# A change to a kernel

A Trainium2 kernel in Tile. Each change is traced through the code before it is run; then its result is given, and at the end why.

## The inputs

From the reference program:

~~~python
D_MODEL = 1024
BATCH = 1
SEQ = 2048
DEPTH = 1
PLE_DIM = 256
EPS = 1e-6
GM_WIDTH = 512
GM_GROUPS = 8
GM_CHUNK = 128
HG_HEADS = 4
HG_KEY = 128
HG_VAL = 128
HG_CHUNK = 64
HG_KW = HG_HEADS * HG_KEY
HG_VW = HG_HEADS * HG_VAL
IN_SPLITS = [GM_WIDTH, GM_WIDTH, HG_KW, HG_KW, HG_VW, HG_VW, D_MODEL, D_MODEL]
IN_COLS = sum(IN_SPLITS)
N_GROUPS = 4
EXP_PER_GROUP = 8
N_EXPERTS = N_GROUPS * EXP_PER_GROUP
TOP_K = 2
D_EXPERT = 512
MOE_BLOCK = 128
kernel_name = "hybrid_gmlp_hgrn2_hmoe_block"
_drawn_inputs = setup_inputs
def setup_inputs(seed: int = 0) -> dict:
    key = jax.random.key(seed)
    ks = jax.random.split(key, 24)
    def nrm(k, shape, scale):
        return jax.random.normal(k, shape, jnp.float32) * scale
    def gain(k, shape):
        return 1.0 + 0.05 * jax.random.normal(k, shape, jnp.float32)
    L = DEPTH
    return {
        "x": nrm(ks[0], (BATCH, SEQ, D_MODEL), 1.0),
        "p": nrm(ks[1], (DEPTH, BATCH, SEQ, PLE_DIM), 1.0),
        "g_mix": gain(ks[2], (L, D_MODEL)),
        "w_in": nrm(ks[3], (L, D_MODEL, IN_COLS), D_MODEL ** -0.5),
        "gm_ln_g": gain(ks[4], (L, GM_WIDTH)),
        "gm_ln_b": nrm(ks[5], (L, GM_WIDTH), 0.02),
        "gm_w_sp": nrm(ks[6], (L, GM_GROUPS, GM_CHUNK, GM_CHUNK), 0.1 * GM_CHUNK ** -0.5),
        "gm_b_sp": gain(ks[7], (L, GM_GROUPS, GM_CHUNK)),
        "w_up_a": nrm(ks[8], (L, GM_WIDTH, D_MODEL), GM_WIDTH ** -0.5),
        "hg_lb_param": gain(ks[9], (L + 1, HG_KW)),
        "hg_norm_g": gain(ks[10], (L, HG_VW)),
        "w_up_b": nrm(ks[11], (L, HG_VW, D_MODEL), HG_VW ** -0.5),
        "w_out": nrm(ks[12], (L, D_MODEL, D_MODEL), D_MODEL ** -0.5),
        "g_ffn": gain(ks[13], (L, D_MODEL)),
        "w_grp": nrm(ks[14], (L, D_MODEL, N_GROUPS), D_MODEL ** -0.5),
        "w_exp": nrm(ks[15], (L, D_MODEL, N_EXPERTS), D_MODEL ** -0.5),
        "w1": nrm(ks[16], (L, N_EXPERTS, D_MODEL, D_EXPERT), D_MODEL ** -0.5),
        "w3": nrm(ks[17], (L, N_EXPERTS, D_MODEL, D_EXPERT), D_MODEL ** -0.5),
        "w2": nrm(ks[18], (L, N_EXPERTS, D_EXPERT, D_MODEL), D_EXPERT ** -0.5),
        "g_ple": gain(ks[19], (L, D_MODEL)),
        "w_pg": nrm(ks[20], (L, D_MODEL, D_MODEL), D_MODEL ** -0.5),
        "w_ple": nrm(ks[21], (L, PLE_DIM, D_MODEL), PLE_DIM ** -0.5),
        "g_final": gain(ks[22], (D_MODEL,)),
    }
def setup_inputs(seed=0):
    import zlib
    import numpy as np
    out = dict(_drawn_inputs(seed))
    spreads = {}
    factors = {'gm_ln_g': 26.176, 'gm_ln_b': 42.9, 'hg_lb_param': 21.832, 'g_ple': 6.708}
    for name, (base, spread) in spreads.items():
        noise = np.random.default_rng([zlib.crc32(name.encode()), seed]).standard_normal(out[name].shape)
        drawn = base * np.exp(spread * noise) if base else spread * noise
        out[name] = __import__('jax').numpy.asarray(drawn.astype(out[name].dtype))
    for name, factor in factors.items():
        out[name] = (out[name] * factor).astype(out[name].dtype)
    return out
~~~

## The kernel

This version passes the check below. Parts that the changes do not touch are left out, as marked.

~~~python
from contextlib import ExitStack
import concourse.bass as bass
import concourse.tile as tile
from concourse import mybir
from concourse._compat import with_exitstack
from concourse.masks import make_identity
F32 = mybir.dt.float32
F32R = mybir.dt.float32r
BF16 = mybir.dt.bfloat16
I32 = mybir.dt.int32
U32 = mybir.dt.uint32
U8 = mybir.dt.uint8
AF = mybir.ActivationFunctionType
OP = mybir.AluOpType
# ... lines 15 to 18 left out
NOSYNC = mybir.DependencyInfo(mybir.DependencyClass.NoSync, mybir.DependencyReason.DATA)
PSUM = bass.MemoryType.PSUM
DRAM = bass.MemoryType.DRAM
T = 2048
D = 1024
KT = D // 128
NT = T // 128
TB = 512
NB = T // TB
MB = TB // 128
GW = 512
HW = 512
NH = 4
PLE = 256
NG = 4
EPG = 8
NE = 32
DE = 512
EPS = 1e-6
BIG = 1e30
GB = 7
RB = 3
UB = 30
SPL = 5
W2B = 8
HGRN = "forget0 R query0 R decay0 og0 R og20 forget1 R att0 query1 state0 decay1 og1 read0 R og21 forget2 R R R norm0 att1 query2 decay2 og2 state1 forget3 read1 R norm1 att2 og22 og3 query3 R state2 decay3 R G og23 att3 G read2 G state3 norm2 G read3 norm3"
BEGIN = "P0 h2 l2 P1"
GAPS = "h2 P0 l2", "P1"
# ... lines 47 to 53 stand in the diff
XB = 6
PB = 5
SB = 3
STEPS = "load+30 product+00 add+20 r add+21 r turn+20 product+01 sigmoid-11 squares+20 squares+21 mult-11 r plus-11 r squares-10 squares-11 sigmoid+00 hi+20 hi+21 r r r lo+20 r lo+21 r r mult+00 r plus+00 r store-20"
LAST1 = "product+00 product+01 product+02 sigmoid-11 r r r r r r r r r r r r store-20 mult-11 plus-11 squares-10 squares-11 scale-10 store-10 sigmoid+00 mult+00 plus+00 sigmoid+01 mult+01 plus+01"
LAST2 = "squares-10 gain-10 some-11 part-10 sigmoid-12 mult-12 plus-12 some-12 root-10 ends-10"
PGE = 3
FIRST = "load+00 W3 load+10 load+20 w0 w1 P0 w2 P1 w3 P2 w4 P3 w5 P4 P5 sig P6 add+00 add+01 turn+00 hi+00 lo+00 hi+01 lo+01 P7 w6 w7 product+00 add+10 add+11 turn+10 squares+00 squares+01 squares+10 squares+11 add+20 add+21 both hi+10 lo+10 hi+11 lo+11 product+01 turn+20 sigmoid+00 hi+20 lo+20 hi+21 lo+21 mult+00 plus+00 squares+20 squares+21 load+30 gfin"
POOLG = 3
FILL = "HHHHEFFFFFFFFF"
def bcast_rows(ap, n, parts=128):
    return bass.AP(tensor=ap.tensor, offset=ap.offset, ap=[[0, parts], [1, n]])
def token_rows(vec, tv, pgrp):
    vec.tensor_single_scalar(tv, tv, 1, op=OP.arith_shift_right)
    vec.tensor_scalar(tv, tv, 4.0, pgrp, op0=OP.mult, op1=OP.add)
@with_exitstack
def tile_hybrid_block(ctx: ExitStack, tc: tile.TileContext, a, out):
    nc = tc.nc
    vec, act, pool, pe = nc.vector, nc.scalar, nc.gpsimd, nc.tensor
    x = a["x"][0]
    p_in = a["p"][0, 0]
    w_in = a["w_in"][0]
    out_r = out[0]
    const = ctx.enter_context(tc.tile_pool(name="const", bufs=1))
    dram = ctx.enter_context(tc.tile_pool(name="dram", bufs=1, space=DRAM))
# ... lines 79 to 82 left out
    x1_d = [dram.tile([128, D], F32, name=f"x1_d{m}") for m in range(NT)]
    ps_a = ctx.enter_context(tc.tile_pool(name="ps_a", bufs=4, space=PSUM))
    ps_b = ctx.enter_context(tc.tile_pool(name="ps_b", bufs=4, space=PSUM))
    def mm():
        return ps_a.tile([128, 512], F32, name="pa")
# ... lines 88 to 99 left out
    junk = const.tile([128, 512], BF16, name="junk")
# ... lines 101 to 108 left out
    def rsqrt(y, v, tmp, on_pool=False):
        vec.tensor_scalar(y.bitcast(I32), v.bitcast(I32), -0.5, 1597463007.0, op0=OP.mult, op1=OP.add)
        for _ in range(3):
            if on_pool:
                pool.tensor_tensor(tmp, y, y, op=OP.mult)
                pool.tensor_tensor(tmp, tmp, v, op=OP.mult)
                pool.tensor_scalar(tmp, tmp, -0.5, 1.5, op0=OP.mult, op1=OP.add)
# ... lines 116 to 119 left out
            vec.scalar_tensor_tensor(y, tmp, 1.5, y, op0=OP.add, op1=OP.mult)
    def rms_scale(ss, n, pl, on_pool=False):
# ... lines 122 to 124 left out
        vec.tensor_tensor(tot, ss[:, :, 0], ss[:, :, 1], op=OP.add)
        vec.tensor_scalar(tot, tot, 1.0 / D, EPS, op0=OP.mult, op1=OP.add)
        rsqrt(rs, tot, tmp, on_pool)
        return rs
    with ExitStack() as fin, ExitStack() as route_ctx, ExitStack() as moe_ctx:
        mix_ctx = ExitStack()
        t2 = fin.enter_context(tc.tile_pool(name="t2", bufs=1))
        wple = t2.tile([128, 2, D], F32, name="wple")
        pT = t2.tile([128, 2, TB], F32, name="pT")
        pq = route_ctx.enter_context(tc.tile_pool(name="pq", bufs=1))
        mr = route_ctx.enter_context(tc.tile_pool(name="mr", bufs=1))
        rt = route_ctx.enter_context(tc.tile_pool(name="rt", bufs=1))
        sm = route_ctx.enter_context(tc.tile_pool(name="sm", bufs=2))
        wx = route_ctx.enter_context(tc.tile_pool(name="wx", bufs=8))
        r13 = [fin.enter_context(tc.tile_pool(name="r13a", bufs=4, side="right", reuse_waits="tile"))]
        gran = mix_ctx.enter_context(tc.tile_pool(name="gran", bufs=GB, side="right"))
        wraw = mix_ctx.enter_context(tc.tile_pool(name="wraw", bufs=RB, side="right"))
        mc = mix_ctx.enter_context(tc.tile_pool(name="mc", bufs=1, side="right"))
        wk = mix_ctx.enter_context(tc.tile_pool(name="wk", bufs=UB, side="right"))
        C = {}
        def u(name, dt=F32):
            return wk.tile([128, TB], dt, name=name, tag="u")
        def mcols(name, src, n):
# ... lines 148 to 158 stand in the diff
            if POOLG <= n < POOLG + 3:
                k = min(KT - 1, 2 * (n - POOLG) + 1)
                after(whi, C["h"][k][0])
                after(wlo, C["h"][k][1])
            return hi, lo
        def split(src):
            hi = u("hi", F32R)
            act.activation(hi, src, AF.Copy)
            lo = u("lo", F32R)
            vec.tensor_tensor(lo, src, hi.bitcast(F32), op=OP.subtract)
            return hi, lo
        def fm(w, c0, xs):
            n_k = w.shape[0] // 128
            wv = w.rearrange("(h k p) c -> h p k c", p=128, k=4)
            ps = mm()
            for kh in range(n_k // 4):
                hi, lo = wgran(wv[kh][:, :, c0:c0 + 128], 4, 128)
                for k4 in range(4):
                    k = 4 * kh + k4
                    xhi, xlo = xs[k]
                    pe.matmul(ps, hi[:, k4], xhi, start=k == 0, stop=False)
                    pe.matmul(ps, hi[:, k4], xlo, start=False, stop=False)
                    pe.matmul(ps, lo[:, k4], xhi, start=False, stop=k == n_k - 1)
# ... lines 182 to 203 stand in the diff
            C["hng"] = mcols("hng", a["hg_norm_g"][0], NH)
            lbp = [mcols(f"lbp{i}", a["hg_lb_param"][i], NH) for i in range(2)]
            lbm = mc.tile([128, NH], F32, name="lbm")
            after(vec.tensor_tensor(lbm, lbp[0], lbp[1], op=OP.max), C["h"][-1][1])
            for i in range(2):
                vec.tensor_tensor(lbp[i], lbp[i], lbm, op=OP.subtract)
                act.activation(lbp[i], lbp[i], AF.Exp)
            vec.tensor_tensor(lbm, lbp[0], lbp[1], op=OP.add)
            vec.reciprocal(lbm, lbm)
            C["lb"] = lb = mc.tile([128, NH], F32, name="lb")
            vec.tensor_tensor(lb, lbp[0], lbm, op=OP.mult)
            C["oml"] = oml = mc.tile([128, NH], F32, name="oml")
            vec.tensor_scalar(oml, lb, -1.0, 1.0, op0=OP.mult, op1=OP.add)
            C["moml"] = moml = mc.tile([128, NH], F32, name="moml")
            vec.tensor_scalar(moml, oml, -1.0, None, op0=OP.mult)
            ones = mc.tile([128, 128], F32, name="ones")
            vec.memset(ones, 1.0 / 128.0)
            C["ones"] = mc.tile([128, 128], F32R, name="onesr")
            vec.tensor_copy(C["ones"], ones)
            C["cmask"] = cmask = mc.tile([128, TB], F32, name="cmask")
            vec.memset(cmask, 1.0)
# ... lines 225 to 236 left out
            C["S0"] = [[mc.tile([128, 128], F32, name=f"S0_{h}_{i}") for i in range(2)] for h in range(NH)]
            for h in range(NH):
                vec.memset(C["S0"][h][0], 0.0)
        def setup_gmlp():
# ... lines 241 to 261 left out
            for j in range(4):
                for g in range(2):
                    c0 = (2 * j + g) * 64
                    pe.matmul(pt[64 * g:64 * g + 64, j * 128:(j + 1) * 128], lnb[:, c0:c0 + 64],
                              wspT[:, 2 * j + g], start=True, stop=True)
            vec.tensor_tensor(gmB, pt.rearrange("p (j t) -> p j t", j=4), bsp, op=OP.add)
        def setup_route():
            C["gffn"] = gffn = mr.tile([128, D], F32, name="gffn")
            after(nc.sync.dma_start(gffn, bcast_rows(a["g_ffn"][0], D)), C["gran"])
# ... lines 271 to 273 left out
            for w, c0, c1 in ((a["w_grp"][0], 0, NG), (a["w_exp"][0], NG, NG + NE)):
                nc.sync.dma_start(wrf[:, :, c0:c1], w.rearrange("(k p) c -> p k c", p=128))
# ... lines 276 to 286 left out
            C["before"] = before = mr.tile([128, 128], BF16, name="before")
# ... lines 288 to 310 left out
        def load_x(b):
            xs = []
            ss = sm.tile([128, MB, 2], F32, name="ss")
            for m in range(MB):
                r0 = b * TB + m * 128
                hs = []
                for c in range(2):
                    xt = wx.tile([128, TB], F32, name="xt", tag="xt")
                    nc.sync.dma_start(xt, x[r0:r0 + 128, 512 * c:512 * c + 512])
                    act.activation(junk, xt, AF.Square, accum_out=ss[:, m, c:c + 1])
                    hs.append(xt)
                xs.append(hs)
            parts = [((0, 1), rms_scale(ss[:, 0:2], 2, sm)), ((2, 3), rms_scale(ss[:, 2:4], 2, sm))] if b == 0 else \
                [(range(MB), rms_scale(ss, MB, sm))]
            for c in range(2):
                for ms, rs in parts:
                    for m in ms:
                        vec.tensor_scalar(xs[m][c], xs[m][c], rs[:, m - ms[0]:m - ms[0] + 1], None, op0=OP.mult)
            return xs
        def build_h(xs):
            h = []
            for k in range(KT):
                pt = px()
                for m in range(MB):
                    pe.transpose(pt[:, m * 128:(m + 1) * 128], xs[m][k // 4][:, (k % 4) * 128:(k % 4) * 128 + 128],
# ... lines 336 to 338 left out
                hi, lo = t[:, 2 * (k % 2)], t[:, 2 * (k % 2) + 1]
                c0 = act.activation(hi, pt, AF.Copy, scale=gmix[:, k:k + 1])
                c1 = vec.scalar_tensor_tensor(lo, pt, gmix[:, k:k + 1], hi.bitcast(F32), op0=OP.mult, op1=OP.subtract)
                h.append((hi, lo))
                C.setdefault("h", []).append((c0, c1))
            return h
        class Head:
            def __init__(self, b, h, it, h_t):
                self.b, self.h, self.it, self.h_t = b, h, it, h_t
                self.hs = slice(h * 128, (h + 1) * 128)
            def col(self, n):
                return C[n][:, self.h:self.h + 1]
            def forget(self):
                ps = fm(w_in, 1536 + 128 * self.h, self.h_t)
                self.sf = u("sf")
                act.activation(self.sf, ps, AF.Sigmoid)
            def query(self):
                ps = fm(w_in, 1024 + 128 * self.h, self.h_t)
                self.qs = u("qs")
                act.activation(self.qs, ps, AF.Sigmoid)
                vec.tensor_tensor(self.qs, ps, self.qs, op=OP.mult)
            def og(self):
                self.pg = fm(w_in, 2560 + 128 * self.h, self.h_t)
            def og2(self):
                self.so = u("so")
                act.activation(self.so, self.pg, AF.Sigmoid)
            def decay(self):
# ... lines 366 to 368 left out
                vec.tensor_scalar(kk, kk, self.col("moml"), self.col("oml"), op0=OP.mult, op1=OP.add)
                bb = u("bb")
                vec.tensor_tensor_scan(bb, C["cmask"], lf, 0.0, OP.mult, OP.add)
# ... lines 372 to 383 left out
            def att(self):
                pa = px().rearrange("p (m t) -> p m t", m=4)
                for m in range(MB):
                    ms = slice(m * 128, (m + 1) * 128)
                    pe.matmul(pa[:, m, :], self.en[:, ms], self.z[:, ms], start=True, stop=True)
                pk = px()
                for m in range(MB):
                    ms = slice(m * 128, (m + 1) * 128)
                    pe.transpose(pk[:, ms], self.te[:, ms], ident)
                self.kt = u("kt")
                act.activation(self.kt, pk, AF.Copy)
                self.am = C["attm"][self.h % 2]
                vec.copy_predicated(self.am, C["amask"], pa)
            def state(self):
                self.Ss = [C["S0"][self.h][self.b % 2]]
                pd = [px().rearrange("p (m v) -> p m v", m=4) for _ in range(2)]
                for c in range(8):
                    m, r0 = c // 2, (c % 2) * 64
                    pe.matmul(pd[c % 2][:, m], self.kt[r0:r0 + 64, m * 128:(m + 1) * 128],
                              self.it[m][r0:r0 + 64, self.hs], start=True, stop=True)
                sg = [u("sg").rearrange("p (c v) -> p c v", c=4) for _ in range(2)]
                for c in range(8):
                    dst = sg[c // 4][:, c % 4] if c < 7 else C["S0"][self.h][(self.b + 1) % 2]
                    vec.scalar_tensor_tensor(dst, self.Ss[c], self.eb[:, c * 64 + 63:c * 64 + 64], pd[c % 2][:, c // 2],
                                             op0=OP.mult, op1=OP.add)
                    self.Ss.append(dst)
            def read(self):
                self.po = px()
                for m in range(MB):
                    o = self.po[:, m * 128:(m + 1) * 128]
                    pe.matmul(o, self.it[m][:, self.hs], self.am[:, m], start=m == 0, stop=False, skip_group_check=True)
                    for c in range(2):
                        pe.matmul(o[:, 64 * c:64 * c + 64], self.Ss[2 * m + c],
                                  self.z[:, 128 * m + 64 * c:128 * m + 64 * c + 64],
                                  start=False, stop=m == MB - 1 and c == 1, skip_group_check=True)
                self.oq = u("oq")
                act.activation(self.oq, self.po, AF.Square)
                self.sq = split(self.oq)
            def norm(self):
                pm = px()
                for i, part in enumerate(self.sq):
                    pe.matmul(pm, C["ones"], part, start=i == 0, stop=i == 1)
                rr = self.oq
                act.activation(rr, pm, AF.Ln, bias=eps)
                act.activation(rr, rr, AF.Exp, scale=-0.5)
                vec.tensor_tensor(rr, self.po, rr, op=OP.mult)
                vec.scalar_tensor_tensor(rr, rr, self.col("hng"), self.so, op0=OP.mult, op1=OP.mult)
# ... lines 431 to 442 stand in the diff
                t = u("ut")
                act.activation(t, ps, AF.Gelu_apprx_tanh)
                ut.append(t)
                yield
            mv = sm.tile([128, MB, 2], F32, name="mv")
            for m in range(MB):
                st = sm.tile([128, 6], F32, name="st")
                vec.bn_stats(st, vt[m])
                vec.bn_aggr(mv[:, m], st)
            vr = sm.tile([128, MB], F32, name="vr")
            vy = sm.tile([128, MB], F32, name="vy")
            vtmp = sm.tile([128, MB], F32, name="vtmp")
            vec.tensor_scalar(vr, mv[:, :, 1], EPS, None, op0=OP.add)
            rsqrt(vy, vr, vtmp)
            for m in range(MB):
                vec.tensor_scalar(vt[m], vt[m], mv[:, m, 0:1], vy[:, m:m + 1], op0=OP.subtract, op1=OP.mult)
            for j in range(4):
                ps = px()
                for m in range(MB):
                    for g in range(2):
                        c0 = (2 * j + g) * 64
                        pe.matmul(ps[64 * g:64 * g + 64, m * 128:(m + 1) * 128], vt[m][:, c0:c0 + 64],
                                  C["wspT"][:, 2 * j + g], start=True, stop=True)
                t1 = u("t1")
                vec.scalar_tensor_tensor(t1.rearrange("p (m t) -> p m t", t=128),
                                         ps.rearrange("p (m t) -> p m t", t=128), C["lng"][:, j:j + 1],
                                         C["gmB"][:, j:j + 1, :].to_broadcast([128, MB, 128]),
                                         op0=OP.mult, op1=OP.add)
                vec.tensor_tensor(t1, t1, ut[j], op=OP.mult)
                ya.append(split(t1))
            yield
        def gated(w_up, gate0, j, h_t, y):
            ps = fm(w_in, gate0 + 128 * j, h_t)
            s = u("sgate")
            act.activation(s, ps, AF.Sigmoid)
            ps = fm(w_up, 128 * j, y)
            vec.tensor_tensor(s, ps, s, op=OP.mult)
            return s
        scat = []
        def ple_rows(m4, raw):
            nc.sync.dma_start(raw, p_in[m4 * TB:m4 * TB + TB].rearrange("(m p) c -> p m c", p=128))
        def ple_turn(raw, to):
            for k in range(2):
                pp = px()
                for m in range(MB):
                    pe.transpose(pp[:, m * 128:(m + 1) * 128], raw[:, m, k * 128:(k + 1) * 128], ident)
                vec.tensor_copy(to[:, k], pp)
        def ple_tile(m, turned, o, cols=range(2)):
            for c in cols:
                cs = slice(512 * c, 512 * c + 512)
                ps = mm()
                for k in range(2):
                    pe.matmul(ps, turned[:, k, m * 128:(m + 1) * 128], wple[:, k, cs], start=k == 0, stop=k == 1)
                act.activation(o[:, cs], ps, AF.Copy)
        def load_x1(b):
            x1 = []
            for m in range(MB):
                r0 = b * TB + m * 128
                hs = []
                for c in range(2):
                    xr = wx.tile([128, TB], F32, name="x1l", tag="xt") if b + 1 == NB else u("x1")
                    nc.sync.dma_start(xr, x[r0:r0 + 128, 512 * c:512 * c + 512])
                    hs.append(xr)
# ... lines 506 to 522 stand in the diff
                pe.transpose(pt[:, m * 128:(m + 1) * 128], x1[m][k // 4][:, (k % 4) * 128:(k % 4) * 128 + 128], ident)
            g = C["gcol"][:, k:k + 1]
            hi = new("hi", F32R)
            act.activation(hi, pt, AF.Copy, scale=g)
            lo = new("lo", F32R)
            vec.scalar_tensor_tensor(lo, pt, g, hi.bitcast(F32), op0=OP.mult, op1=OP.subtract)
            return hi, lo
        def logits(pl, k, part):
            hi, lo = part
            if k == 0:
                pe.matmul(pl[:100], C["wr"][:, k], hi, start=True, stop=False)
            pe.matmul(pl[:36], C["wr"][:, k, 0:36], lo, start=False, stop=False)
            if k:
                pe.matmul(pl[:100], C["wr"][:, k], hi, start=False, stop=k == KT - 1)
        def router(b, x1, ss, pl, k0, new, new_h):
            pl = pl or mm()
            part = None
            for k in range(k0, KT):
                last, part = part, column(k, x1, new)
                if last:
                    logits(pl, k - 1, last)
                if k == KT - 2:
                    rs = rms_scale(ss, MB, sm)
                if k < KT - 1:
                    yield
            logits(pl, KT - 1, part)
            lt = new("lt")
            act.activation(lt[:100], pl[:100], AF.Copy)
            yield
# ... lines 552 to 554 left out
            yield from route(b, pt, rs)
            for m in range(MB):
                mt = b * MB + m
                hx = new_h()
                for c in range(2):
                    for P in range(2):
                        cs = slice(256 * P, 256 * P + 256)
                        jk = lambda t: t.rearrange("p (j k) -> p j k", k=KT)
                        vec.scalar_tensor_tensor(hx[c][:, cs].rearrange("p (k j) -> p j k", k=KT), jk(x1[m][c][:, cs]),
                                                 rs[:, m:m + 1], jk(C["gffn"][:, 512 * c:512 * c + 512][:, cs]),
                                                 op0=OP.mult, op1=OP.mult)
                    (nc.sync if b + 1 == NB else pool).dma_start(
                        h2_d[mt * 512:(mt + 1) * 512].rearrange("(t P) c -> t P c", P=4)[:, 2 * c:2 * c + 2],
                        hx[c].rearrange("p (P f) -> p P f", P=2))
                yield
        def route(b, pt, rs):
            L = rt.tile([128, MB, 36], F32, name="L")
            act.activation(L, pt[:, :, 0:36], AF.Copy)
            vec.tensor_tensor(L, L, pt[:, :, 64:100], op=OP.add)
# ... lines 574 to 585 left out
            vec.tensor_tensor(ep.rearrange("p m (g e) -> p m g e", g=NG),
                              L[:, :, NG:].rearrange("p m (g e) -> p m g e", g=NG),
                              gq[:, :, :, None].to_broadcast([128, MB, NG, EPG]), op=OP.add)
# ... lines 589 to 600 left out
            vec.tensor_tensor(ab, oh[:, :, 0], oh[:, :, 1], op=OP.add)
            yield
            pr = px().rearrange("p (m c) -> p m c", m=MB)
            for m in range(MB):
                pe.matmul(pr[:, m, 0:NE], C["before"], ab[:, m], start=True, stop=False)
                for mm in range(m):
                    pe.matmul(pr[:, m, 0:NE], C["onesb"], ab[:, mm], start=False, stop=False)
# ... lines 608 to 611 left out
            for j in range(2):
                vec.tensor_reduce(rk[:, :, j], oh[:, :, j], axis=AX.X, op=OP.add)
            ad = rt.tile([128, MB, 2], I32, name="ad")
            vec.scalar_tensor_tensor(ad, rk, float(NE), ef, op0=OP.mult, op1=OP.add)
# ... lines 616 to 623 left out
            for m in range(MB):
                vec.tensor_tensor(C["acc"], C["acc"], ab[:, m], op=OP.add)
# ... lines 626 to 630 left out
            vec.tensor_reduce(pg, ge, axis=AX.X, op=OP.add)
# ... lines 632 to 637 left out
            vec.tensor_scalar(er, ed, 1.0, None, op0=OP.add)
            vec.reciprocal(er, er)
            gs = slice(b * MB, (b + 1) * MB)
# ... lines 641 to 643 left out
            yield
        def u_pair():
            return [u("hx") for _ in range(2)]
# ... lines 647 to 650 left out
        def load_expert(i):
            e = ORDER[i]
            w13, w2 = [], []
            for t in range(4):
                raw = r13[i % 2].tile([128, 2, 2, 512], F32, name="w13r", tag="w13")
                for n in range(2):
                    w = (a["w1"], a["w3"])[n][0, e].rearrange("(p k) c -> p k c", k=KT)
                    ld = nc.sync.dma_start(raw[:, n], w[:, 2 * t:2 * t + 2])
                    if i:
                        behind_rows(ld)
                w13.extend((raw[:, :, 0], raw[:, :, 1]))
                yield
            for k in range(4):
                w2.append(rw.tile([128, D], F32, name="w2r", tag="w2", bufs=W2B))
                ld = nc.sync.dma_start(w2[k], a["w2"][0, e, 128 * k:128 * k + 128])
                if i:
                    behind_rows(ld)
            yield w13, w2
        loading = load_expert(0)
        xs = load_x(0)
        gmix = mcols("gmix", a["g_mix"][0], KT)
        h_t = build_h(xs)
        pend = None
        for b in range(NB):
# ... lines 675 to 685 stand in the diff
            hd = [Head(b, h, it, h_t) for h in range(NH)]
            for step in HGRN.split():
                if step == "G":
                    if b == 0 and "wspT" not in C:
                        setup_gmlp()
                    next(gm, None)
                elif step == "R":
                    next(ro, None)
                else:
                    getattr(hd[int(step[-1])], step[:-1])()
            for _ in ro:
                pass
            for _ in gm:
                pass
            yb = [d.out for d in hd]
            if b == 0:
                setup_route()
            if b + 1 < NB:
                xs = load_x(b + 1)
            else:
                pturn = {1: pT, 2: pq.tile([128, 2, TB], F32, name="pT2"), 3: pT}
                praw = pq.tile([128, MB, PLE], F32, name="praw")
                after(nc.sync.dma_start(wple, a["w_ple"][0].rearrange("(k p) c -> p k c", p=128)), C["gran"])
                for m4 in range(1, 3):
                    ple_rows(m4, praw)
                    ple_turn(praw, pturn[m4])
                ple_rows(3, praw)
            ma = [gated(a["w_up_a"][0], 3072, j, h_t, ya) for j in range(8)]
            x1 = load_x1(b)
            mg = []
            for j in range(8):
                s = gated(a["w_up_b"][0], 4096, j, h_t, yb)
                vec.tensor_tensor(s, ma[j], s, op=OP.add)
                mg.append(split(s))
            if b + 1 < NB:
# ... lines 721 to 731 stand in the diff
                logits(pl, k, part)
            pend = (b, x1, ss, pl, len(parts))
        last = router(*pend, u, lambda: h_pair())
        for _ in range(EARLY):
            next(last)
        pt = px()
        pe.matmul(pt[:, 0:NE], C["onesb"], C["acc"], start=True, stop=True)
        vec.tensor_copy(counts, pt[0:1, 0:NE])
        code = sm.tile([1, 3, NG], F32, name="code")
        for j, top in enumerate((128.0, 160.0, 192.0)):
            bit = C["bits"][:, j]
            vec.scalar_tensor_tensor(bit, pt[0:1, 0:NE], top, bit, op0=OP.is_gt, op1=OP.mult)
            vec.tensor_reduce(code[:, j], bit.rearrange("o (g i) -> o g i", i=EPG), axis=AX.X, op=OP.add)
        vec.tensor_tensor(code[:, 0], code[:, 0], code[:, 1], op=OP.add)
        vec.tensor_tensor(codes, code[:, 0], code[:, 2], op=OP.add)
        mix_ctx.close()
        xe = moe_ctx.enter_context(tc.tile_pool(name="xe", bufs=1, side="right", reuse_waits="tile"))
        rw = moe_ctx.enter_context(tc.tile_pool(name="rw", bufs=1, side="right", reuse_waits="tile"))
        rh_ctx = ExitStack()
        rh = rh_ctx.enter_context(tc.tile_pool(name="rh", bufs=4, side="right", reuse_waits="tile"))
        pgraw = []
        def load_pg(k2, behind=None):
            t = r13[0].tile([128, 2, D], F32, name="pgraw", tag="w13")
            ld = nc.sync.dma_start(t, a["w_pg"][0, 256 * k2:256 * k2 + 256].rearrange("(k p) c -> p k c", p=128))
            if behind:
                after(ld, behind)
            pgraw.extend((t[:, 0], t[:, 1]))
# ... lines 759 to 772 left out
        def put(y, idx):
            n = D // y.shape[1]
            st = pool.indirect_dma_start(out=y_d.rearrange("r (q c) -> (r q) c", q=n),
                                         out_offset=bass.IndirectOffsetOnAxis(ap=idx, axis=0),
                                         in_=y, in_offset=None, bounds_check=2 * T * n - 1, oob_is_err=False)
            for o in puts:
                tc.declare_no_dep(st.ins, o.ins, reason="rows of other assignments")
            puts.append(st)
        def turn_rows(to, g):
            vec.transpose(to.rearrange("p k (q i) -> p k q i", i=32), g.rearrange("p q (k j) -> p k q j", j=32))
        class Expert:
            def __init__(self, i):
                self.e = ORDER[i]
                self.parts = {}
# ... lines 787 to 798 left out
            def x(self):
                self.xhi = xl.tile([128, KT, 128], F32R, name="xhi", tag="xhi", bufs=2)
                act.activation(self.xhi, self.xr[:, :, 0:128], AF.Copy)
            def y(self):
                self.xlo = xl.tile([128, KT, 128], F32R, name="xlo", tag="xlo", bufs=2)
                vec.tensor_tensor(self.xlo, self.xr[:, :, 0:128], self.xhi.bitcast(F32), op=OP.subtract)
            def raw(self, k):
                return self.w13[k] if k < KT else self.w2[k - KT].rearrange("p (n c) -> p n c", n=2)
            def split(self, name, k):
                return self.kept.get((name, k)) or xe.tile([128, 2, 512], F32R, name=name, tag=name, bufs=SPL)
            def keep(self, ks):
                self.ph = [mm() for _ in range(2)]
                self.kept = {(name, k): self.split(name, k) for k in ks for name in ("ehi", "elo")}
            def hi(self, k):
                t = self.split("ehi", k)
                act.activation(t, self.raw(k), AF.Copy)
                self.parts[k] = t, None
            def lo(self, k):
                hi = self.parts[k][0]
                t = self.split("elo", k)
                vec.tensor_tensor(t, self.raw(k), hi.bitcast(F32), op=OP.subtract)
                self.parts[k] = hi, t
            def P(self, k):
                hi, lo = self.parts.pop(k)
                for w, xp in ((hi, self.xhi), (lo, self.xhi), (hi, self.xlo)):
                    for n in range(2):
                        pe.matmul(self.ph[n], xp[:, k], w[:, n], start=k == 0 and w is hi and xp is self.xhi,
                                  stop=k == KT - 1 and xp is self.xlo)
# ... lines 827 to 834 left out
            def G(self):
                self.ghi = xl.tile([128, 256], F32R, name="ghi", tag="ghi", bufs=1)
                act.activation(self.ghi, self.pt[:, 0:256], AF.Copy)
# ... lines 838 to 840 left out
                act.activation(self.gt, self.pt[:, 256:512], AF.Copy)
            def B(self, k):
                if k == 0:
                    self.py = [px() for _ in range(2)]
                js = slice(128 * (k % 2), 128 * (k % 2) + 128)
                if k < 2:
                    hi, lo = self.parts.pop(KT + k)
                    pairs = [(self.ghi, hi), (self.ghi, lo), (self.glo, hi)]
                else:
                    pairs = [(self.gt, self.raw(KT + k))]
# ... lines 851 to 853 left out
            def Y(self):
                y = xe.tile([128, D], F32, name="y", tag="y", bufs=2)
                for c in range(2):
                    act.activation(y[:, 512 * c:512 * c + 512], self.py[c], AF.Copy)
                put(y, yi[:, self.e:self.e + 1])
            def some(self, s, gaps):
                pa, pt, pz = px(), px(), px()
                for k in range(KT):
                    for q in range(4):
                        pe.matmul(pa[32 * q:32 * q + 32, 0:256], self.xr[:, k, 128 + 32 * s:160 + 32 * s],
                                  self.w13[k][:, :, 128 * q:128 * q + 128], start=k == 0, stop=k == KT - 1,
                                  skip_group_check=True)
# ... lines 866 to 870 left out
                st = xl.tile([128, 128], F32, name="st", tag="sg", bufs=2)
                vec.tensor_copy(st, pt[:, 0:128])
                next(gaps, None)
                for k in range(4):
                    for q in range(4):
                        pe.matmul(pz[32 * q:32 * q + 32, 0:256], st[:, 32 * k:32 * k + 32],
                                  self.w2[k][:, 256 * q:256 * q + 256], start=k == 0, stop=k == 3,
                                  skip_group_check=True)
                yz = xl.tile([128, 256], F32, name="yz", tag="yz", bufs=1)
                act.activation(yz, pz[:, 0:256], AF.Copy)
                put(yz, ym[s][:, self.e:self.e + 1])
            def rest(self):
                e = self.e
                n = nc.values_load(counts[0:1, e:e + 1], min_val=0, max_val=T)
                with tc.For_i(192, n, 128) as r:
# ... lines 886 to 897 left out
                    xt = xe.tile([128, KT, 128], F32, name="xt", tag="y", bufs=2)
                    turn_rows(xt, gx)
                    ph = [mm() for _ in range(2)]
# ... lines 901 to 910 left out
                    py = [px() for _ in range(2)]
# ... lines 912 to 916 left out
                    for c in range(2):
                        act.activation(yr[:, 512 * c:512 * c + 512], py[c], AF.Copy)
                    put(yr, yv)
        def ple():
            for m4 in range(1, NB):
                if m4 == 3:
                    ple_turn(praw, pturn[3])
                for m in range(MB):
# ... lines 925 to 928 left out
                    yield
# ... lines 930 to 947 left out
        for j in range(2):
            vec.tensor_scalar(ym[j], te[:, 4 + j], 4.0, pgrp, op0=OP.mult, op1=OP.add)
        for q in range(4):
            ps = slice(32 * q, 32 * q + 32)
            vec.tensor_copy(yi[ps], te[ps, q])
        for _ in fill:
# ... lines 954 to 956 left out
        r13.append(moe_ctx.enter_context(tc.tile_pool(name="r13b", bufs=4, side="right", reuse_waits="tile")))
        xl = moe_ctx.enter_context(tc.tile_pool(name="xl", bufs=1, reuse_waits="tile"))
# ... lines 959 to 961 left out
        def load(src, top):
            done = len(nc.cur_bb.bb.instructions)
            n = nc.values_load(src, min_val=0, max_val=top)
            loads.extend(nc.cur_bb.bb.instructions[done:])
            return n
        done = len(nc.cur_bb.bb.instructions)
        for k in range(2):
            ex[0].hi(k)
            ex[0].lo(k)
# ... lines 971 to 976 left out
        def do(x, words):
            for word in words.split():
# ... lines 979 to 981 left out
                name = {"h": "hi", "v": "hi", "H": "hi", "l": "lo", "u": "lo", "L": "lo"}.get(name, name)
                getattr(x, name)(*([k] if word[1:] else []))
        def gaps(x, words, label, code, bit):
            for i, some in enumerate(words):
# ... lines 986 to 989 left out
                yield
        with tc.manual_schedule():
            ex[0].keep(())
            do(ex[0], BEGIN)
            for i in range(NE + 1):
# ... lines 995 to 999 left out
                elif now:
                    nc.sync.dma_start(gple, a["g_ple"][0].rearrange("(n p) -> p n", p=128))
                    for k2 in range(PGE):
                        load_pg(k2)
# ... lines 1004 to 1018 left out
                if then:
                    then.keep((2,))
                    begun = dict(then.parts)
                if now:
# ... lines 1023 to 1028 left out
                    if then:
                        then.parts = begun
# ... lines 1031 to 1033 left out
        wg_p = fin.enter_context(tc.tile_pool(name="wg_p", bufs=1, side="right", reuse_waits="tile"))
        fp = fin.enter_context(tc.tile_pool(name="fp", bufs=3, side="right", reuse_waits="tile"))
        fs = fin.enter_context(tc.tile_pool(name="fs", bufs=4, side="right", reuse_waits="tile"))
        gfin = fs.tile([128, D], F32, name="gfin", bufs=1)
        y_v = y_d.rearrange("(m p j) d -> m p j d", p=128, j=2)
        class Tile:
            def __init__(self, mt):
                self.mt = mt
                self.xt = fp.tile([128, D], F32, name="xt", bufs=XB)
                nc.sync.dma_start(self.xt, x1_d[mt])
                self.yt = fp.tile([128, 2, D], F32, name="yt", bufs=2)
                self.load = nc.sync.dma_start(self.yt, y_v[mt])
                if mt >= MB:
                    self.pt = fp.tile([128, D], F32, name="pt", bufs=PB)
                    nc.sync.dma_start(self.pt, ple_d[mt])
                self.ps, self.sg = [], {}
                ends = CUTS if mt + 1 == NT else (0, 512, D)
                self.cs = [slice(*e) for e in zip(ends, ends[1:])]
                self.ws = [e.stop - e.start for e in self.cs]
            def add(self, j):
                vec.scalar_tensor_tensor(self.xt, self.yt[:, j], gate[:, self.mt, j:j + 1], self.xt,
                                         op0=OP.mult, op1=OP.add)
            def squares(self, c):
                if c == 0:
                    self.ss = fs.tile([128, 4], F32, name="ss", bufs=6)
                act.activation(junk, self.xt[:, 512 * c:512 * c + 512], AF.Square, accum_out=self.ss[:, c:c + 1])
            def some(self, c):
                act.activation(junk[:, 0:self.ws[c]], self.xt[:, self.cs[c]], AF.Square, accum_out=self.ss[:, c:c + 1])
            def scale(self, n):
                for _ in scales([self]):
                    pass
            def part(self, n):
                v = self.ss[:, 3:4]
                vec.tensor_scalar(v, self.ss[:, 0:1], self.ss[:, 1:2], 1.0 / D, op0=OP.add, op1=OP.mult)
                vec.tensor_scalar(v, v, EPS, None, op0=OP.add)
            def root(self, n):
                v, y, tmp = (fs.tile([128, 1], F32, name=name, bufs=6) for name in ("rv", "ry", "rt"))
                vec.scalar_tensor_tensor(v, self.ss[:, 2:3], 1.0 / D, self.ss[:, 3:4], op0=OP.mult, op1=OP.add)
                rsqrt(y, v, tmp)
                self.rs = y
            def turn(self, n):
# ... lines 1075 to 1077 left out
                for k2 in range(2):
                    pp = px().rearrange("p (k c) -> p k c", k=4)
                    for k4 in range(4):
                        k = 4 * k2 + k4
                        pe.transpose(pp[:, k4], self.xt[:, k * 128:(k + 1) * 128], ident)
                    self.pp.append(pp)
            def hi(self, k2):
                act.activation(self.hhi[:, 4 * k2:4 * k2 + 4], self.pp[k2], AF.Copy)
            def lo(self, k2):
                ks = slice(4 * k2, 4 * k2 + 4)
                vec.tensor_tensor(self.hlo[:, ks], self.pp[k2], self.hhi[:, ks].bitcast(F32), op=OP.subtract)
            def product(self, c):
                cs = self.cs[c]
                ps = mm()[:, 0:self.ws[c]]
                for k in range(KT):
                    hi, lo = wpg[k]
                    pe.matmul(ps, self.hhi[:, k], hi[:, cs], start=k == 0, stop=False)
                    pe.matmul(ps, self.hhi[:, k], lo[:, cs], start=False, stop=False)
                    pe.matmul(ps, self.hlo[:, k], hi[:, cs], start=False, stop=k == KT - 1)
                self.ps.append(ps)
            def sigmoid(self, c):
                self.sg[c] = fp.tile([128, 512], F32, name="sg", bufs=SB)[:, 0:self.ws[c]]
                act.activation(self.sg[c], self.ps[c], AF.Sigmoid, scale=self.rs)
            def mult(self, c):
                vec.tensor_tensor(self.sg[c], self.sg[c], (self.pt if self.mt >= MB else done[self.mt])[:, self.cs[c]],
                                  op=OP.mult)
            def plus(self, c):
                o = self.xt[:, self.cs[c]]
                vec.tensor_tensor(o, o, self.sg[c], op=OP.add)
            def gain(self, n):
                vec.tensor_tensor(self.xt[:, 0:512], self.xt[:, 0:512], gfin[:, 0:512], op=OP.mult)
            def ends(self, n):
                cs = slice(0, 512), slice(512, D)
                act.activation(self.xt[:, cs[0]], self.xt[:, cs[0]], AF.Copy, scale=self.rs)
                vec.scalar_tensor_tensor(self.xt[:, cs[1]], self.xt[:, cs[1]], self.rs, gfin[:, cs[1]],
                                         op0=OP.mult, op1=OP.mult)
                for c in cs:
                    nc.sync.dma_start(out_r[self.mt * 128:(self.mt + 1) * 128, c], self.xt[:, c])
            def store(self, n):
                vec.scalar_tensor_tensor(self.xt, self.xt, self.rs, gfin, op0=OP.mult, op1=OP.mult)
                pool.dma_start(out_r[self.mt * 128:(self.mt + 1) * 128], self.xt)
        def scales(ts):
            n = len(ts)
            v, y, tmp = (fs.tile([128, n], F32, name=name, bufs=6) for name in ("rv", "ry", "rt"))
            for i, t in enumerate(ts):
                vec.tensor_tensor(v[:, i:i + 1], t.ss[:, 0:1], t.ss[:, 1:2], op=OP.add)
                t.rs = y[:, i:i + 1]
            yield
            vec.tensor_scalar(v, v, 1.0 / D, EPS, op0=OP.mult, op1=OP.add)
            yield
            vec.tensor_scalar(y.bitcast(I32), v.bitcast(I32), -0.5, 1597463007.0, op0=OP.mult, op1=OP.add)
            yield
            for _ in range(3):
                vec.tensor_tensor(tmp, y, y, op=OP.mult)
                yield
                vec.scalar_tensor_tensor(tmp, tmp, -0.5, v, op0=OP.mult, op1=OP.mult)
                yield
                vec.scalar_tensor_tensor(y, tmp, 1.5, y, op0=OP.add, op1=OP.mult)
                yield
        ts, done, wpg, turn = {}, [], [], None
        def step(mt, word):
# ... lines 1139 to 1143 left out
            elif word == "sig":
                act.activation(junk[:, 0:1], eps, AF.Sigmoid)
            elif word[0] == "W":
                load_pg(int(word[1:]), ts[0].load)
            elif word[0] == "w":
                k = int(word[1:])
                hi = wg_p.tile([128, D], F32R, name=f"pghi{k}")
                lo = wg_p.tile([128, D], F32R, name=f"pglo{k}")
                g = gple[:, k:k + 1]
                if k in POOLK:
                    pool.tensor_scalar(pgraw[k], pgraw[k], g, None, op0=OP.mult)
                    act.activation(hi, pgraw[k], AF.Copy)
                    pool.tensor_tensor(lo, pgraw[k], hi.bitcast(F32), op=OP.subtract)
                else:
                    act.activation(hi, pgraw[k], AF.Copy, scale=g)
                    vec.scalar_tensor_tensor(lo, pgraw[k], g, hi.bitcast(F32), op0=OP.mult, op1=OP.subtract)
                wpg.append((hi, lo))
# ... lines 1161 to 1165 left out
            else:
                name, i, n = word[:-3], mt + int(word[-3:-1]), int(word[-1])
# ... lines 1168 to 1173 left out
        for mt in range(NT + 1):
            turn = scales([ts[i] for i in (mt - 2, mt + 1) if i in ts]) if mt > 0 else None
            for word in (LAST2 if mt == NT else LAST1 if mt == NT - 1 else STEPS if mt else FIRST).split():
                if word == "both":
                    for _ in scales([ts[0], ts[1]]):
                        pass
                else:
                    step(mt, word)
        in_order(begun)
_INS = ["x", "p", "g_mix", "w_in", "gm_ln_g", "gm_ln_b", "gm_w_sp", "gm_b_sp", "w_up_a", "hg_lb_param",
        "hg_norm_g", "w_up_b", "w_out", "g_ffn", "w_grp", "w_exp", "w1", "w3", "w2", "g_ple", "w_pg",
# ... lines 1185 to 1201 left out
~~~

## The check

Each version is built for the chip and then run in the instruction-level simulator with its race detector on. The run must end, and the outputs must be finite and agree with the reference within bounds. A version can fail by a data race, a semaphore race, a deadlock, NaN or inf, wrong values, a read of memory that it has not written, or a refusal by the build. The simulator fills memory that was never written with NaN and refuses most reads of bytes that still belong to an earlier tile. Tile gives a tile its slot at its first write; tiles of one tag take their slots in the order in which the code first writes them, while other ready work may be reordered; a deadlock over slots is found when the kernel is built.

## Change 1, to the kernel above

~~~diff
--- before.py
+++ after.py
@@ -47,7 +47,7 @@
 PART = "n h3 T G l3 P2 B0 X h4 l4 B1 h5 l5 x B2 h6 l6 y B3 h7 l7 P3 P4 Y v0 u0 m P5 v1 u1 P6 H0 L0 P7 H1 L1 S"
 ORDER = [EPG * g + i for i in range(EPG) for g in (0, 1, 3, 2)]
 EARLY = 4
-E0 = 0, 0, 2, 2
+EARLYW = 4
 LASTP = 2
 POOLK = 7,
 CUTS = 0, 512, 768, 1024
@@ -148,11 +148,11 @@
             t = mc.tile([128, n], F32, name=name)
             nc.sync.dma_start(t, src.rearrange("(n p) -> p n", p=128))
             return t
-        def wgran(src, n2, n3):
-            raw = wraw.tile([128, n2, n3], F32, name="wraw", tag="wraw")
+        def wgran(src, *n):
+            raw = wraw.tile([128, *n], F32, name="wraw", tag="wraw")
             C["gran"] = nc.sync.dma_start(raw, src)
-            hi = gran.tile([128, n2, n3], F32R, name="whi", tag="whi")
-            lo = gran.tile([128, n2, n3], F32R, name="wlo", tag="wlo")
+            hi = gran.tile([128, *n], F32R, name="whi", tag="whi")
+            lo = gran.tile([128, *n], F32R, name="wlo", tag="wlo")
             n = C["n"] = C.get("n", -1) + 1
             whi = act.activation(hi, raw, AF.Copy)
             wlo = (pool if n < POOLG else vec).tensor_tensor(lo, raw, hi.bitcast(F32), op=OP.subtract)
@@ -182,22 +182,17 @@
             return ps
         def tm(w, c0, xs, between=None):
             n_k = w.shape[0] // 128
-            wv = w.rearrange("(h k p) c -> h p k c", p=128, k=2)
-            ps = [mm() for _ in range(2)]
-            for kh in range(n_k // 2):
-                hi, lo = wgran(wv[kh][:, :, c0:c0 + 256], 2, 256)
-                if between and kh == 1:
+            ps = [mm() for _ in range(MB)]
+            for k in range(n_k):
+                hi, lo = wgran(w[128 * k:128 * k + 128, c0:c0 + 512], 512)
+                if between and k == 2:
                     between()
-                for k2 in range(2):
-                    k = 2 * kh + k2
-                    xhi, xlo = xs[k]
-                    for m in range(MB):
-                        o = ps[m // 2][:, (m % 2) * 256:(m % 2) * 256 + 256]
-                        s = slice(m * 128, m * 128 + 128)
-                        st = k == 0 and m % 2 == 0
-                        pe.matmul(o, xhi[:, s], hi[:, k2], start=st, stop=False, skip_group_check=True)
-                        pe.matmul(o, xhi[:, s], lo[:, k2], start=False, stop=False, skip_group_check=True)
-                        pe.matmul(o, xlo[:, s], hi[:, k2], start=False, stop=k == n_k - 1, skip_group_check=True)
+                xhi, xlo = xs[k]
+                for m in range(MB):
+                    s = slice(m * 128, m * 128 + 128)
+                    pe.matmul(ps[m], xhi[:, s], hi, start=k == 0, stop=False)
+                    pe.matmul(ps[m], xhi[:, s], lo, start=False, stop=False)
+                    pe.matmul(ps[m], xlo[:, s], hi, start=False, stop=k == n_k - 1)
             return ps
         mc.tile([128, 1024], F32, name="gap")
         def setup_hgrn():
@@ -431,12 +426,11 @@
                 self.out = split(rr)
         def gmlp(h_t, ya):
             vt = [u("vt") for _ in range(MB)]
-            for cg in range(2):
-                ps = tm(w_in, 512 + 256 * cg, h_t)
-                for m in range(MB):
-                    act.activation(vt[m][:, cg * 256:cg * 256 + 256], ps[m // 2][:, (m % 2) * 256:(m % 2) * 256 + 256],
-                                   AF.Gelu_apprx_tanh)
-                yield
+            ps = tm(w_in, 512, h_t)
+            for m in range(MB):
+                act.activation(vt[m], ps[m], AF.Gelu_apprx_tanh)
+            yield
+            yield
             ut = []
             for f in range(4):
                 ps = fm(w_in, 128 * f, h_t)
@@ -506,17 +500,13 @@
                 x1.append(hs)
             return x1
         def out_proj(b, mg, x1, ss, between):
-            for cg in range(4):
-                c = cg // 2
-                ps = tm(a["w_out"][0], 256 * cg, mg, lambda: between(cg))
+            for c in range(2):
+                ps = tm(a["w_out"][0], 512 * c, mg, lambda: between(c))
                 for m in range(MB):
-                    d = x1[m][c][:, (cg % 2) * 256:(cg % 2) * 256 + 256]
-                    vec.tensor_tensor(d, d, ps[m // 2][:, (m % 2) * 256:(m % 2) * 256 + 256], op=OP.add)
-                if cg % 2:
-                    for m in range(MB):
-                        mt = b * MB + m
-                        (pool if b + 1 < NB or c == 0 else nc.sync).dma_start(x1_d[mt][:, 512 * c:512 * c + 512], x1[m][c])
-                        act.activation(junk, x1[m][c], AF.Square, accum_out=ss[:, m, c:c + 1])
+                    mt = b * MB + m
+                    vec.tensor_tensor(x1[m][c], x1[m][c], ps[m], op=OP.add)
+                    (pool if b + 1 < NB or c == 0 else nc.sync).dma_start(x1_d[mt][:, 512 * c:512 * c + 512], x1[m][c])
+                    act.activation(junk, x1[m][c], AF.Square, accum_out=ss[:, m, c:c + 1])
         def column(k, x1, new):
             pt = px()
             for m in range(MB):
@@ -675,11 +665,9 @@
             if b == 0:
                 setup_hgrn()
             it = [u("it") for _ in range(MB)]
-            for cg in range(2):
-                ps = tm(w_in, 2048 + 256 * cg, h_t)
-                for m in range(MB):
-                    act.activation(it[m][:, cg * 256:cg * 256 + 256], ps[m // 2][:, (m % 2) * 256:(m % 2) * 256 + 256],
-                                   AF.Copy)
+            ps = tm(w_in, 2048, h_t)
+            for m in range(MB):
+                act.activation(it[m], ps[m], AF.Copy)
             ya = []
             gm = gmlp(h_t, ya)
             ro = router(*pend, u, u_pair) if pend else iter(())
@@ -721,11 +709,11 @@
                 h_t = build_h(xs)
             ss = sm.tile([128, MB, 2], F32, name="ss1")
             parts = []
-            def columns(cg):
-                if b + 1 == NB:
-                    for _ in range(E0[cg]):
+            def columns(c):
+                if b + 1 == NB and c == 1:
+                    for _ in range(EARLYW):
                         next(loading)
-                    parts.extend(column(k, x1, u) for k in {2: range(4), 3: range(4, 6)}.get(cg, ()))
+                    parts.extend(column(k, x1, u) for k in range(4))
             out_proj(b, mg, x1, ss, columns)
             pl = mm() if parts else None
             for k, part in enumerate(parts):
~~~

### Trace

1. The diff, hunk by hunk.
 - Constants: `E0 = 0, 0, 2, 2` goes and `EARLYW = 4` comes; `EARLY = 4` stays.
 - `wgran(src, *n)`: shape only. Tags `wraw` (RB = 3) and `whi`/`wlo` (GB = 7).
 - `tm`: two PSUM tiles for 256 columns become four tiles for 512 columns, one granule per k. Pool `ps_a`, 4 bufs.
 - `gmlp`: one `tm` and two bare yields; tag `u` (`vt`).
 - `out_proj`: 2 passes instead of 4.
 - `it`: one `tm`.
 - `columns`: 4 early columns instead of 6, all at c = 1.

2. `wgran`. The call `wgran(w[128*k:128*k+128, c0:c0+512], 512)` gives raw [128, 512], 2048 bytes per partition. The old calls gave 2·256·4 = 2048 bytes, and `fm` still gives 4·128·4 = 2048. Inside, `n` is a tuple until `n = C["n"] = ...` rebinds it, after its last use as a shape. This closes with no growth.

3. `tm` arithmetic. `ps[m]` is [128, 512] F32, 2048 bytes, exactly one bank. The Trainium skill's PSUM page limits a matmul output to one bank and lets `first_mm` clear the bank's written bits. Each bank now has one group, `start=k == 0`, closed at k = 7 by `xlo`·`hi`. Trips k = 0, 3 and 7 read rows 0, 384 and 896 of w. For `w_in` the columns are 512:1024 and 2048:2560, the same ranges as before. The values are right.

4. Can `tm` get four banks at once? `ps_a` has `bufs=4`, and `mm()` is shared with `fm`. No `ps[m]` is finished before k = 7, and at k = 0 all four are first written. So `tm` needs every slot of the tag, and any earlier `mm()` tile must be releasable without help from `tm`. The call sites follow.

5. The `it` site. It runs before `ro` starts, as `router` is a generator whose `pl or mm()` runs at the first `R`. Earlier `mm()` tiles have readers traced earlier. The early `pl` exists only in the last block, after `out_proj`. This site closes.

6. `out_proj`. `between(c)` at k = 2 calls `column`, which takes `px()` from `ps_b`, so no fifth `ps_a` tile. Columns 0 to 3 read `x1[m][0]`, finished in pass c = 0. Their `u` tiles number 8, beside 16 from `mg`, 24 in all against UB = 30; the old count was 12 + 16 = 28. `next(loading)` runs 4 times, as before. This closes.

7. The `gmlp` site, reached by the first `G` of `HGRN`. The string reads `og22 og3 query3 R state2 decay3 R G og23`. Parsed by `step[:-1]` and `step[-1]`, `og3` runs `self.pg = fm(w_in, ...)` for head 3 and keeps an `mm()` tile. `og23` is head 3's `og2`: `self.so = u("so")` and `act.activation(self.so, self.pg, AF.Sigmoid)`. So the only printed reader of head 3's `pg` is traced after the `G` that calls `tm`. Live need: `pg` plus four `ps` tiles is 5, against 4 slots. In the old form it was 1 + 2 = 3.

8. Can the scheduler lift the sigmoid ahead of `tm`? Its input is ready once `og3`'s matmuls end. Its output `so` is a tile of tag `u`, first written after those of the `G` step in the code. That step's `vt[0..3]` also carry tag `u`, and their first writes are `act.activation(vt[m], ps[m], AF.Gelu_apprx_tanh)`. First writes in one tag keep code order, so `so` must follow `vt[0]` to `vt[3]`, even with free `u` slots.

9. Can `vt[3]` be written first? It reads `ps[3]`, the fourth tile. `ps[0]`, `ps[1]` and `ps[2]` take three slots, once `query3`'s tile and the older ones are released by readers already traced. `ps[3]` needs the slot held by `pg`. The cycle is:
 - `ps[3]`'s first matmul waits for the release of `pg`;
 - that release waits for head 3's sigmoid;
 - the sigmoid's `so` waits for `vt[3]`'s first write;
 - `vt[3]` waits for `ps[3]`.

10. Could one of the first three `ps` tiles finish early and give up its slot to `ps[3]`? That needs `ps[0]` to run k = 0..7 before `ps[3]` starts. Every `whi`/`wlo` granule is read by all four m, so none is released before `ps[3]` has used it. `GB = 7` slots hold k = 0..6; k = 7 needs the slot of k = 0, which waits for `ps[3]`. This escape is shut too. The old `tm` had 4 granules and two banks and met neither limit. `ps_b` does not help, since `mm()` uses only `ps_a`.

11. Does the first block escape? `setup_gmlp()` runs before `next(gm, None)` there but does not move `og23`. With b = 0, `ro` is empty and the `R` steps do nothing, so the cycle is already present in block 0. The two bare yields only keep the count of later `G` steps.

12. `router` in the last block. Formerly `k0` = 6, so the yields were k = 6, after `lt`, after `ab`, then one more, provided the left-out lines hold none. Now `k0` = 4, and the four `next(last)` stop at k = 4, 5, 6 and after `lt`. The `vec.tensor_tensor(C["acc"], ...)` of block 3 then comes after `pe.matmul(pt[:, 0:NE], C["onesb"], C["acc"], ...)`, so `counts` misses 512 tokens. `lt`, a `wk` tile, would also still be unread when `mix_ctx.close()` runs. This is a second fault: wrong expert counts with unprocessed rows, and a tile read after its pool closed. What the builder does with such a read is not shown. The reached yield follows from printed lines, since extra hidden yields could only delay `acc` further.

13. Weighing. Step 12 is certain but would show mostly in a run, from missing rows of `y_d`. Steps 7 to 10 give a slot cycle in block 0 that no reordering breaks, and slot cycles are found while the kernel is built. The forecast is a deadlock between `ps_a` and tag `u`; the late `acc` and `lt` rank second.

Verdict before the run: it deadlocks (chance of passing: 3 in 100).

### Result

The version deadlocked.

~~~text
DeadlockException: Deadlock detected!
Tile xt_4783 (needed by I-4784, InstDMACopy from kernel.py::314) is waiting for a slot of tag 'xt' (without tag= or offset=, a tile's tag is its name) of pool 'wx' (bufs=8); all of that tag's slots are held by xt_1768, xt_1771, xt_1774, xt_1777, xt_1780, xt_1783, xt_1786, xt_1789.
Tile whi_1341 (needed by I-1343, InstActivation from kernel.py::157) is waiting for a slot of tag 'whi' (without tag= or offset=, a tile's tag is its name) of pool 'gran' (bufs=7); all of that tag's slots are held by whi_1215, whi_1233, whi_1251, whi_1269, whi_1287, whi_1305, whi_1323.
Tile wraw_1466 (needed by I-1467, InstDMACopy from kernel.py::153) is waiting for a slot of tag 'wraw' (without tag= or offset=, a tile's tag is its name) of pool 'wraw' (bufs=3); all of that tag's slots are held by wraw_1339, wraw_1396, wraw_1414.
Tile pa_1212 (needed by I-1228, InstMatmult from kernel.py::193) is waiting for a slot of tag 'pa' (without tag= or offset=, a tile's tag is its name) of pool 'ps_a' (bufs=4); all of that tag's slots are held by pa_1057, pa_1209, pa_1210, pa_1211.
If the tiles on a line above must be live at the same time, raise bufs= for their tag or give some of them another tag.
  line 1186, in kernel: with tile.TileContext(nc) as tc:
~~~

## Trying a fix

Steps 7 to 10 found it: pa_1057 is head 3's `pg`, pa_1209 to pa_1211 are `ps[0]` to `ps[2]`, pa_1212 is `ps[3]`, and whi_1341 is the eighth granule behind seven held. Reading `pg` before `G` frees the bank; step 12's late `acc` needs `EARLY` 6.

~~~diff
--- before.py
+++ after.py
@@ -42,10 +42,10 @@
 SPL = 5
 W2B = 8
-HGRN = "forget0 R query0 R decay0 og0 R og20 forget1 R att0 query1 state0 decay1 og1 read0 R og21 forget2 R R R norm0 att1 query2 decay2 og2 state1 forget3 read1 R norm1 att2 og22 og3 query3 R state2 decay3 R G og23 att3 G read2 G state3 norm2 G read3 norm3"
+HGRN = "forget0 R query0 R decay0 og0 R og20 forget1 R att0 query1 state0 decay1 og1 read0 R og21 forget2 R R R norm0 att1 query2 decay2 og2 state1 forget3 read1 R norm1 att2 og22 og3 query3 R state2 decay3 R og23 G att3 G read2 G state3 norm2 G read3 norm3"
 BEGIN = "P0 h2 l2 P1"
 GAPS = "h2 P0 l2", "P1"
 PART = "n h3 T G l3 P2 B0 X h4 l4 B1 h5 l5 x B2 h6 l6 y B3 h7 l7 P3 P4 Y v0 u0 m P5 v1 u1 P6 H0 L0 P7 H1 L1 S"
 ORDER = [EPG * g + i for i in range(EPG) for g in (0, 1, 3, 2)]
-EARLY = 4
+EARLY = 6
 EARLYW = 4
 LASTP = 2
~~~

With `og23` first, `so` precedes `vt[0]` in tag `u`, so all four `ps_a` banks come free for `tm`; a router's `pl` is read by the eighth `R`. The live `u` count after both steps is unchanged. Six `next(last)` calls pass k = 4, 5, 6, `lt`, `ab` and the `acc` update, if the left-out lines hold no yield. The remaining risk is a `u` or granule shortage in left-out setup code. Chance of passing: 84 in 100.

The patched version passed the check.

The run confirms that the patched version builds and passes in the simulator; it was not run on a chip. Moving `og23` ahead of the first `G` cures the slot cycle and keeps the four-bank `tm`. It gives up only the old place of head 3's sigmoid. The moved `og23` was not run with `EARLY = 4`, so the run does not prove that the value 4 would fail.

## Why change 1 failed

The deciding rule is the stated slot rule: first writes within one tag keep code order, so free `u` slots could not let the sigmoid overtake the `vt` tiles. Before the change the same `HGRN` order was protected by the narrower `tm`, which needed 1 + 2 = 3 tiles of four.

The second fault found by reading has its own rule: `counts` may be taken only after the last block's `acc` update, so the number of `next(last)` calls must grow when the router starts at an earlier column. Six early columns protected `EARLY = 4` before the change. No run showed this fault.

On a chip. The build stops while the instructions are being ordered, so no program exists and nothing reaches a chip.

The trace in hindsight. The forecast was right; steps 7 to 10 decided it. The message has no line for tag `u`, so that `so` waits behind `vt[3]` rests on the stated slot rule, and the passing run with `og23` moved agrees with it. Step 6 took `px()` to draw on `ps_b`, whose body is left out. Step 12's account of `lt` rests partly on left-out lines. Its count holds on the printed yields: from `k0` = 4, `EARLY = 4` ends after `lt`, before block 3's `acc` update. In the patched version `EARLY = 6` reaches the yield that 4 reached from `k0` = 6.

To carry over. When a generator or helper is widened to hold more slots of a tag at once, list the tiles of that tag whose readers are traced after the call. If those and the helper's tiles together exceed `bufs`, check whether the readers can run before the helper needs the slots; a reader cannot when it is the first write of an output that shares a tag with a tile that the helper first writes only after it has them. When work moves between an early part and a counted generator, recount the `next` calls.
